# A change to a kernel

A Trainium2 kernel in Tile. Each change is traced through the code before it is run; then its result is given, and at the end why.

## The inputs

From the reference program:

~~~python
D_MODEL = 1024
BATCH = 1
SEQ = 256
DEPTH = 2
N_MIXERS = 4
HEAD_DIM = 64
N_HEADS_GROUP = D_MODEL // (N_MIXERS * HEAD_DIM)
GROUP_WIDTH = N_HEADS_GROUP * HEAD_DIM
MIX_WIDTH = N_MIXERS * GROUP_WIDTH
Q_BLK = 128
GRID_W = 64
NA_ROWS = 8
NA_COLS = 16
DIFF_QK_DIM = HEAD_DIM // 2
DIL_PATTERNS = ((128, 1), (512, 4), (2048, 16))
MLA_Q_RANK = D_MODEL // 4
MLA_KV_RANK = D_MODEL // 8
MLA_NOPE = HEAD_DIM
MLA_ROPE = HEAD_DIM // 2
MLA_V = HEAD_DIM
ROPE_THETA = 10000.0
T5_BUCKETS = 32
T5_MAX_DIST = 1024
T5_HEADS = 2 * N_HEADS_GROUP
D_FF = ((8 * D_MODEL + 3 * 256 - 1) // (3 * 256)) * 256
IN_WIDTH = 9 * GROUP_WIDTH + MLA_Q_RANK + MLA_KV_RANK + MLA_ROPE
EPS = 1e-6
SB_HEADS = D_MODEL // HEAD_DIM
SW_Q_HEADS = D_MODEL // HEAD_DIM
SW_KV_HEADS = max(1, SW_Q_HEADS // 8)
SW_GROUP = SW_Q_HEADS // SW_KV_HEADS
SW_IN = (SW_Q_HEADS + 2 * SW_KV_HEADS) * HEAD_DIM
WINDOW = 128
BLOCK = 128
ROPE_THETA_2 = 500000.0
ROT_DIM = HEAD_DIM // 4
N_MIXERS_2 = 2
def setup_inputs(seed=0):
    out = dict(first_inputs(seed))
    for name, value in second_inputs(seed + 1).items():
        if name != "x":
            out[name + "_2"] = value
    return out
def setup_inputs(seed=0):
    import zlib
    import numpy as np
    out = dict(_drawn_inputs(seed))
    spreads = {}
    factors = {'na_rpb': 3.742,
     'mla_q_norm': 8.0,
     'mla_kv_norm': 5.839,
     'norm_gains_2': 2.668,
     'sw_q_gain_2': 8.0,
     'sw_k_gain_2': 8.0,
     'sw_sinks_2': 125.171}
    for name, (base, spread) in spreads.items():
        noise = np.random.default_rng([zlib.crc32(name.encode()), seed]).standard_normal(out[name].shape)
        drawn = base * np.exp(spread * noise) if base else spread * noise
        out[name] = __import__('jax').numpy.asarray(drawn.astype(out[name].dtype))
    for name, factor in factors.items():
        out[name] = (out[name] * factor).astype(out[name].dtype)
    return out
~~~

## The kernel

This version passes the check below. Parts that the changes do not touch are left out, as marked.

~~~python
import math
from contextlib import ExitStack
import numpy as np
import concourse.bass as bass
import concourse.tile as tile
from concourse import mybir
from concourse._compat import with_exitstack
F32 = mybir.dt.float32
F32R = mybir.dt.float32r
BF16 = mybir.dt.bfloat16
I32 = mybir.dt.int32
AF = mybir.ActivationFunctionType
ALU = mybir.AluOpType
PSUM = bass.MemoryType.PSUM
D = 1024
# ... lines 16 to 19 left out
EPS = 1e-6
# ... lines 21 to 23 left out
def weight_units():
    units = []
    def add(key, name, idx, k0, nk, c0, nc):
        units.append((key, name, idx, k0, nk, c0, nc))
    def ffn(tag, gate, up, down):
        def dn(f):
            add((tag, "d", f), down[0], down[1], f, 1, 0, D)
        for part, (name, idx, c) in (("g", gate), ("u", up)):
            for j in range(2):
                add((tag, part, "head", j), name, idx, 4 * j, 4, c, 256)
        for f in range(2, NF):
            add((tag, "g", f), gate[0], gate[1], 0, 8, gate[2] + f * 128, 128)
            if f == 3:
                dn(0)
            add((tag, "u", f), up[0], up[1], 0, 8, up[2] + f * 128, 128)
            if f >= 3:
                dn(f - 2)
        dn(NF - 2)
        dn(NF - 1)
    def qkv(tag, name, idx, qc, kc, vc, first):
        for part in first:
            if part == "v":
                for j in range(2):
                    add((tag, "v", j), name, idx, 4 * j, 4, vc, 256)
            else:
                c = qc if part == "q" else kc
                for j in range(2):
                    add((tag, part, j), name, idx, 0, 8, c + 128 * j, 128)
    for l in range(DEPTH):
        for j in range(4):
            add((("low", l), j), "w_in", (l,), 2 * j, 2, 2304, 416)
        add((("uq", l), 0), "w_uq", (l,), 0, 2, 0, 384)
# ... lines 56 to 62 stand in the diff
    for i in range(DEPTH):
        n = "ffn_w_gate_up_2"
        ffn(("ffn2", i, 0), (n, (i, 0), 0), (n, (i, 0), DFF), ("ffn_w_down_2", (i, 0)))
        if i == 0:
            for g in range(4):
                qkv(("sb", g), "sb_w_in_2", (0,), 256 * g, D + 256 * g, 2 * D + 256 * g, "vqk")
            for k in range(8):
                add((("sbo",), k), "sb_w_out_2", (0,), k, 1, 0, D)
        else:
            for g in (4, 0, 1, 2, 3):
                for j in range(2):
                    add((("sw", g), j), "sw_w_in_2", (0,), 4 * j, 4, 256 * g, 256)
            for k in range(8):
                add((("swo",), k), "sw_w_out_2", (0,), k, 1, 0, D)
        ffn(("ffn2", i, 1), (n, (i, 1), 0), (n, (i, 1), DFF), ("ffn_w_down_2", (i, 1)))
    return units
# ... lines 79 to 96 left out
R_SU = R_MK + 256
# ... lines 98 to 127 left out
def t5_buckets():
    rel = np.arange(-255, 256)
    n = np.abs(rel)
    large = 8 + (np.log(np.maximum(n, 1) / 8) / math.log(128) * 8).astype(np.int64)
    return np.where(rel > 0, 16, 0) + np.where(n < 8, n, np.minimum(large, 15))
def two_pi_parts():
    parts, rest = [], 2 * math.pi
    for _ in range(4):
        m, e = math.frexp(rest)
        part = math.ldexp(math.floor(m * 256), e - 8)
        parts.append(part)
        rest -= part
    parts.append(float(np.float32(rest)))
    return parts
@with_exitstack
def kernel_body(ctx: ExitStack, tc: tile.TileContext, x_in, wst, gains, rows, pos, rpb, t5, cst_in, out):
    nc = tc.nc
    PE, ACT, DVE, POOL = nc.tensor, nc.scalar, nc.vector, nc.gpsimd
    pc = ctx.enter_context(tc.tile_pool(name="const", bufs=1))
    wk = ctx.enter_context(tc.tile_pool(name="work", bufs=2))
    pp = ctx.enter_context(tc.tile_pool(name="psum", bufs=4, space=PSUM))
    units = weight_units()
    chunks = []
    at = 0
    slot = []
    for c0 in range(0, len(units), UNITS_PER_CHUNK):
        group = units[c0:c0 + UNITS_PER_CHUNK]
# ... lines 155 to 157 left out
            o += u[4] * u[6]
        chunks.append((at, o))
        at += 128 * o
    index = {u[0]: n for n, u in enumerate(units)}
# ... lines 162 to 167 stand in the diff
        t = wk.tile([128, n], F32, name="raw", tag="raw", bufs=RAW_BUFS)
        nc.sync.dma_start(out=t, in_=wst[off:off + 128 * n].rearrange("(p n) -> p n", p=128))
        raw[c] = t
    def split_piece(n):
        ch, o, w = slot[n]
        while done["load"] <= min(ch + RAW_BUFS - 1, len(chunks) - 1):
            load_chunk(done["load"])
            done["load"] += 1
        hi = wk.tile([128, w], F32R, name="wh", tag="wh", bufs=W_BUFS)
        lo = wk.tile([128, w], F32R, name="wl", tag="wl", bufs=W_BUFS)
        src = raw[ch][:, o:o + w]
        ACT.activation(out=hi, in_=src, func=AF.Copy)
        DVE.tensor_tensor(out=lo, in0=src, in1=hi.bitcast(F32), op=ALU.subtract)
        split[n] = (hi, lo)
        if n + 1 == len(slot) or slot[n + 1][0] != ch:
            del raw[ch]
    def ahead(n):
        while done["split"] <= min(n, len(units) - 1):
            split_piece(done["split"])
            done["split"] += 1
    def unit(key):
# ... lines 189 to 204 stand in the diff
    identb = pc.tile([128, 128], BF16, name="identb")
    bias_d = pc.tile([128, 4, 384], F32, name="bias_d")
    bias_c = pc.tile([128, 4, 384], F32, name="bias_c")
# ... lines 208 to 230 stand in the diff
        while gain_n[0] <= min(n, 10):
            t = wk.tile([128, D], F32, name="gb", tag="gb", bufs=2)
            POOL.dma_start(out=t, in_=gains[gain_n[0]:gain_n[0] + 1, :].broadcast_to([128, D]))
            gain_t[gain_n[0]] = t
            gain_n[0] += 1
    def x_rstd(i):
        ss = small(2, "ss")
        for j in range(2):
# ... lines 239 to 247 stand in the diff
        for j in range(2):
            xn = wk.tile([128, 512], F32, name="xn", tag="p", bufs=3)
            sl = slice(j * 512, (j + 1) * 512)
            DVE.scalar_tensor_tensor(out=xn, in0=x[:, i, sl], scalar=r, in1=gain_t[n][:, sl], op0=ALU.mult, op1=ALU.mult)
# ... lines 252 to 263 left out
    def finish(i, banks, scale, nxt):
        for j in range(2):
            residual(i, j, banks[i][j], scale)
        if nxt == 4:
            r = x_rstd(i)
            for j in range(2):
                sl = slice(j * 512, (j + 1) * 512)
                DVE.scalar_tensor_tensor(out=x[:, i, sl], in0=x[:, i, sl], scalar=r, in1=gain_t[4][:, sl], op0=ALU.mult, op1=ALU.mult)
            nxt = 5
        if nxt is not None:
            norm_pre(nxt, i)
        else:
            for j in range(2):
                sl = slice(j * 512, (j + 1) * 512)
                nc.sync.dma_start(out=out[0, i * 128:(i + 1) * 128, sl], in_=x[:, i, sl])
    def residual(i, j, ps, scale=None):
        sl = slice(j * 512, (j + 1) * 512)
        if scale is None:
            DVE.tensor_tensor(out=x[:, i, sl], in0=ps, in1=x[:, i, sl], op=ALU.add)
        else:
            DVE.scalar_tensor_tensor(out=x[:, i, sl], in0=ps, scalar=scale, in1=x[:, i, sl], op0=ALU.mult, op1=ALU.add)
    def mm3(ps, lh, ll, rh, rl, first, last):
        PE.matmul(ps, lhsT=lh, rhs=rh, start=first, stop=False)
        PE.matmul(ps, lhsT=ll, rhs=rh, start=False, stop=False)
        PE.matmul(ps, lhsT=lh, rhs=rl, start=False, stop=last)
    def gemm_a(key, ps):
        wh, wl = unit(key)
        for k in range(8):
            sl = slice(k * 128, (k + 1) * 128)
            mm3(ps, wh[:, sl], wl[:, sl], hh[:, :, k, :], hl[:, :, k, :], k == 0, k == 7)
            if k == 3:
                yield
        free(key)
        yield
    def gemm_b(keys, outs, n, nk, tiles=(0, 1)):
        for i in tiles:
            for u, key in enumerate(keys):
                wh, wl = unit(key)
                for kk in range(nk):
                    k = u * nk + kk
                    sl = slice(kk * n, (kk + 1) * n)
                    mm3(outs[i], hh[:, i, k, :], hl[:, i, k, :], wh[:, sl], wl[:, sl], k == 0, k == 7)
# ... lines 306 to 340 stand in the diff
    def act_tiles():
        return (wk.tile([128, 256], F32R, name="ah", tag="ah", bufs=8),
                wk.tile([128, 256], F32R, name="al", tag="al", bufs=8))
    def drain(gen):
        for _ in gen:
            pass
    def ffn(tag, scale, nxt):
        if tag == ("ffn", 0):
            load_hank(1)
        acts = {}
        heads = [gbank("gu") for _ in range(2)]
        for i in range(2):
            for part, c in (("g", 0), ("u", 256)):
# ... lines 354 to 359 stand in the diff
            ACT.activation(out=sg, in_=heads[i][:, 0:256], func=AF.Silu)
            DVE.tensor_tensor(out=sg, in0=heads[i][:, 256:512], in1=sg, op=ALU.mult)
            sgs.append(sg)
        order = [(tag, "d", f) for f in range(NF)]
        down = rows_steps(order, lambda c: acts.get(c), scale, nxt)
        def steps(n):
            for _ in range(n):
                next(down, None)
        for f in range(2, NF):
            ps = gbank("gu")
            drain(gemm_a((tag, "g", f), ps[:, 0:256]))
            if f == 2:
# ... lines 372 to 375 left out
                for g in range(2):
                    acts[g] = act_tiles()
                    hilo(pt[:, g * 256:(g + 1) * 256], *acts[g])
# ... lines 379 to 385 left out
            DVE.tensor_tensor(out=sg, in0=ps[:, 256:512], in1=sg, op=ALU.mult)
            acts[f] = act_tiles()
            hilo(sg, *acts[f])
            if 3 <= f < NF - 1:
# ... lines 390 to 425 stand in the diff
                                     scalar=1e30 if start is None else start,
                                     op0=ALU.add, op1=ALU.min, accum_out=mn[:, b:b + 1])
            ACT.activation(out=p[:, sl], in_=t[:, sl], func=AF.Exp, scale=-1.0, bias=mn[:, b:b + 1],
                           accum_out=sm[:, b:b + 1])
    HALVES = (slice(0, 256), slice(256, 512))
    def transposed_p(p, n):
        ps = gbank("pT")
        return ps
    na_t, hanks = {}, {}
    def load_hank(l):
        hanks[l] = []
        for h in range(4):
            t = wk.tile([128, 6, 64], F32, name="hank", tag="cat", bufs=4)
            for rl in range(2):
                POOL.dma_start(out=t[(1 - rl) * 64:(2 - rl) * 64],
                               in_=bass.AP(rpb.tensor, rpb.offset + ((l * 4 + h) * 15 + 5 - rl) * 127,
# ... lines 442 to 452 left out
    def first_attention(l, nxt):
        marks = {}
        vt, qt, kt = {}, {}, {}
# ... lines 456 to 461 stand in the diff
                    yield from gemm_a((("mix", l, m), part, j), ps[:, j * 256:(j + 1) * 256])
                t = wk.tile([128, 2, 256], F32, name="qk", tag="qk", bufs=6)
# ... lines 464 to 478 stand in the diff
        def all_fill():
            yield from qkv_fill(1, 32.0 ** -0.5)
            yield from qkv_fill(0, 0.125)
            yield from qkv_fill(2, 0.125)
            yield from out_fill()
        fill = Filler(all_fill())
# ... lines 485 to 488 left out
        def low(i):
            ps = dbank("low")
            for u, key in enumerate(lows):
                wh, wl = unit(key)
                for kk in range(2):
                    k = 2 * u + kk
                    sl = slice(kk * 416, (kk + 1) * 416)
                    mm3(ps[:, 0:416], hh[:, i, k, :], hl[:, i, k, :], wh[:, sl], wl[:, sl], k == 0, k == 7)
                if i == 1:
                    free(key)
            ss = small(2, "ss")
            jk = wk.tile([128, 512], F32, name="junk", tag="t", bufs=3)
# ... lines 501 to 509 stand in the diff
            DVE.scalar_tensor_tensor(out=c[:, 256:384], in0=ps[:, 256:384], scalar=r[:, 1:2],
                                     in1=row[:, R_MK + 128 * l:R_MK + 128 * (l + 1)], op0=ALU.mult, op1=ALU.mult)
            kc = wk.tile([128, 4, 96], F32, name="kcat", tag="cat", bufs=4)
            t = wk.tile([128, 2, 2, 16], F32, name="rt", tag="rt2", bufs=1)
            src = ps[:, 384:416].rearrange("p (a b) -> p a b", a=2)
            for j in range(2):
                cs = cst[:, C_RK + 32 * i + 16 * j:C_RK + 32 * i + 16 * j + 16].unsqueeze(1).to_broadcast([128, 2, 16])
                DVE.tensor_tensor(out=t[:, j], in0=src, in1=cs, op=ALU.mult)
            def four(ap):
                return ap.unsqueeze(1).to_broadcast([128, 4, 16])
            POOL.tensor_tensor(out=kc[:, :, 64:80], in0=four(t[:, 0, 0, :]), in1=four(t[:, 1, 1, :]), op=ALU.subtract)
            POOL.tensor_tensor(out=kc[:, :, 80:96], in0=four(t[:, 0, 1, :]), in1=four(t[:, 1, 0, :]), op=ALU.add)
            kcat.append(kc)
# ... lines 523 to 528 left out
        def up(i):
            ps = dbank("uq")
            wh, wl = unit((("uq", l), 0))
            for k in range(2):
                sl = slice(k * 384, (k + 1) * 384)
                mm3(ps[:, 0:384], cqh[:, i, k, :], cql[:, i, k, :], wh[:, sl], wl[:, sl], k == 0, k == 1)
            p2 = dbank("ukv")
            vh, vl = unit((("ukv", l), 0))
            mm3(p2, cqh[:, i, 2, :], cql[:, i, 2, :], vh, vl, True, True)
            if i == 1:
                free((("uq", l), 0))
                free((("ukv", l), 0))
            q3 = ps[:, 0:384].rearrange("p (h d) -> p h d", h=4)
            qc = wk.tile([128, 4, 96], F32, name="qcat", tag="cat", bufs=4)
            ACT.activation(out=qc[:, :, 0:64], in_=q3[:, :, 0:64], func=AF.Copy, scale=96.0 ** -0.5)
            t = wk.tile([128, 2, 4, 2, 16], F32, name="rtq", tag="rtq", bufs=1)
            for j in range(2):
                cs = cst[:, C_RQ + 32 * i + 16 * j:C_RQ + 32 * i + 16 * j + 16]
                cs = cs.unsqueeze(1).unsqueeze(1).to_broadcast([128, 4, 2, 16])
                DVE.tensor_tensor(out=t[:, j], in0=q3[:, :, 64:96].rearrange("p h (a b) -> p h a b", a=2), in1=cs, op=ALU.mult)
            POOL.tensor_tensor(out=qc[:, :, 64:80], in0=t[:, 0, :, 0, :], in1=t[:, 1, :, 1, :], op=ALU.subtract)
            POOL.tensor_tensor(out=qc[:, :, 80:96], in0=t[:, 0, :, 1, :], in1=t[:, 1, :, 0, :], op=ALU.add)
            k3 = p2.rearrange("p (h d) -> p h d", h=4)
            ACT.activation(out=kcat[i][:, :, 0:64], in_=k3[:, :, 0:64], func=AF.Copy)
            DVE.tensor_copy(out=v3[:, i].rearrange("p (h d) -> p h d", h=4), in_=k3[:, :, 64:128])
            qcat.append(qc)
        def cat_t(cat, store, hp):
            ps = gbank("tp")
            for h in range(2):
                for i in range(2):
                    o = (2 * h + i) * 128
                    PE.transpose(ps[0:96, o:o + 128], cat[i][:, 2 * hp + h, :], ident)
            t = wk.tile([128, 2, 256], F32, name="qk", tag="qk", bufs=6)
# ... lines 562 to 568 stand in the diff
        up(0)
        low_t(1, c1)
        fill(2)
        up(1)
        if l == 0:
            prepare_more()
        fill(3)
        for hp in range(2):
            cat_t(qcat, qt, hp)
            cat_t(kcat, kt, hp)
            fill(1)
        vt[3] = v3
        state = {}
        def scores(m, h, c=None):
            ps = gbank("s")
            for i in range(2):
                if m == 3:
                    q, k, pr = qt[3, h // 2][:, h % 2], kt[3, h // 2][:, h % 2], slice(0, 96)
                elif c is None:
                    q, k, pr = qt[m][:, h // 2], kt[m][:, h // 2], slice((h % 2) * 64, (h % 2) * 64 + 64)
                else:
                    o = (h % 2) * 64 + 32 * c
                    q, k, pr = qt[m][:, h // 2], kt[m][:, h // 2], slice(o, o + 32)
                PE.matmul(ps[:, i * 256:(i + 1) * 256], lhsT=q[pr, i * 128:(i + 1) * 128], rhs=k[pr, :], start=True, stop=True)
            p = wk.tile([128, 512], F32, name="p", tag="p", bufs=3)
            mn, sm, rc = small(2, "mn"), small(2, "sm"), small(2, "rc")
            if m == 3:
                DVE.tensor_reduce(out=mn, in_=ps.rearrange("p (a b) -> p a b", a=2), axis=mybir.AxisListType.X, op=ALU.max)
                DVE.tensor_scalar(out=mn, in0=mn, scalar1=-1.0, scalar2=None, op0=ALU.mult)
# ... lines 598 to 620 left out
        def plain_head(m, h):
# ... lines 622 to 631 left out
            def s3():
# ... lines 633 to 637 left out
                for kk in range(2):
                    PE.matmul(ps[o:o + 64, 0:256], lhsT=vt[m][:, kk, h * 64:(h + 1) * 64], rhs=pt[:, kk * 256:(kk + 1) * 256],
                              start=kk == 0, stop=kk == 1)
                if h % 2 == 1:
                    a = act_tiles()
                    hilo(ps[:, 0:256], *a)
                    mix[base + h // 2] = a
            return s1, s2, s3
        def diff_head(h):
            def s1():
                fill.until(("qkv", 1))
                p0, r0 = scores(1, h, 0)
                for i in range(2):
                    DVE.tensor_scalar(out=p0[:, HALVES[i]], in0=p0[:, HALVES[i]], scalar1=r0[:, i:i + 1], scalar2=None, op0=ALU.mult)
                fill()
                p1, r1 = scores(1, h, 1)
                DVE.tensor_scalar(out=r1, in0=r1, scalar1=lam[:, l:l + 1], scalar2=-1.0, op0=ALU.mult, op1=ALU.mult)
                for i in range(2):
                    DVE.scalar_tensor_tensor(out=p0[:, HALVES[i]], in0=p1[:, HALVES[i]], scalar=r1[:, i:i + 1],
                                             in1=p0[:, HALVES[i]], op0=ALU.mult, op1=ALU.add)
# ... lines 658 to 660 left out
            def s3():
                pt = state.pop((1, h))
                if h == 0:
                    state[1, "o"] = dbank("o1")
                ps = state[1, "o"]
                for i in range(2):
                    for kk in range(2):
                        PE.matmul(ps[:, i * 256 + h * 64:i * 256 + (h + 1) * 64],
                                  lhsT=pt[:, (kk * 2 + i) * 128:(kk * 2 + i + 1) * 128],
                                  rhs=vt[1][:, kk, h * 64:(h + 1) * 64], start=kk == 0, stop=kk == 1)
                if h == 3:
                    sq = wk.tile([128, 512], F32, name="sq", tag="t", bufs=3)
# ... lines 673 to 680 stand in the diff
                                      in1=r.unsqueeze(2).to_broadcast([128, 8, 64]), op=ALU.mult)
                    POOL.tensor_tensor(out=on3, in0=on3, in1=row[:, R_SU + 64 * l:R_SU + 64 * (l + 1)].unsqueeze(1).to_broadcast([128, 8, 64]),
                                       op=ALU.mult)
                    state[1, "on"] = on
            return s1, s2, s3
        def diff_out():
# ... lines 687 to 691 left out
            for j in range(2):
                a = act_tiles()
                hilo(ps[:, j * 256:(j + 1) * 256], *a)
                mix[2 + j] = a
        def nothing():
            pass
        tasks = [plain_head(3, h) for h in range(4)] + [diff_head(h) for h in range(4)]
        tasks += [plain_head(0, h) for h in range(2)]
        last = plain_head(0, 1)
        s1, s2, s3 = tasks[-1]
        def s3b():
            s3()
# ... lines 704 to 710 stand in the diff
        mix = [None] * 8
        ACT.preload_act_table_set("natural_log_exp_and_others")
        def group(g):
            ps = dbank("v")
            keys = [(("sb", g), "v", j) for j in range(2)]
            gen = gemm_b(keys, [ps[:, 0:256], ps[:, 256:512]], 256, 4)
            yield next(gen)
            yield next(gen)
            if g == 0:
                yield "tile0"
            yield from gen
            t = wk.tile([128, 2, 256], F32, name="v", tag="v", bufs=3)
            ACT.activation(out=t.rearrange("p a b -> p (a b)"), in_=ps, func=AF.Copy)
            vt[g] = t
            for part, store in (("q", qt), ("k", kt)):
                ps = dbank(part)
                for j in range(2):
                    yield from gemm_a((("sb", g), part, j), ps[:, j * 256:(j + 1) * 256])
                t = wk.tile([128, 2, 256], F32, name="qk", tag="qk", bufs=6)
                ACT.activation(out=t.rearrange("p a b -> p (a b)"), in_=ps, func=AF.Copy,
                               scale=0.125 if part == "q" else 1.0)
                store[g] = t
            yield ("qkv", g)
        def out_fill():
            yield from rows_steps([(("sbo",), k) for k in range(8)], lambda c: mix[c], None, nxt)
            yield "out"
        def all_fill():
            for g in range(4):
                yield from group(g)
            yield from out_fill()
# ... lines 741 to 746 stand in the diff
            o = (h % 2) * 64
            pr = slice(o, o + 64)
            def s1():
                fill.until(("qkv", g))
                q, k = qt[g][:, h // 2], kt[g][:, h // 2]
                ps = gbank("z")
                PE.matmul(ps[:, 0:384], lhsT=identb, rhs=maskb, start=True, stop=False)
                PE.matmul(ps[:, 0:256], lhsT=k[pr, 0:128], rhs=q[pr, :], start=False, stop=False)
                PE.matmul(ps[:, 256:384], lhsT=k[pr, 128:256], rhs=q[pr, 128:256], start=False, stop=True)
                a = wk.tile([128, 384], F32, name="az", tag="t", bufs=3)
                ACT.activation(out=a, in_=ps[:, 0:384], func=AF.Abs)
                ACT.activation(out=a, in_=a, func=AF.Exp, scale=-1.0)
                ACT.activation(out=a, in_=a, func=AF.Ln, bias=1.0)
                sp = wk.tile([128, 384], F32, name="sp", tag="p", bufs=3)
                DVE.scalar_tensor_tensor(out=sp, in0=ps[:, 0:384], scalar=0.0, in1=a, op0=ALU.max, op1=ALU.add)
                state[n] = (ps, sp)
            def s2():
                ps, sp = state[n]
                nu, no = cst[:, C_NU:C_NU + 128], cst[:, C_NU:C_NU + 1].to_broadcast([128, 128])
                PE.matmul(ps[:, 0:256], lhsT=nu, rhs=sp[:, 0:256], start=False, stop=False, skip_group_check=True)
                PE.matmul(ps[:, 128:256], lhsT=no, rhs=sp[:, 256:384], start=False, stop=False, skip_group_check=True)
                PE.matmul(ps[:, 256:384], lhsT=nu, rhs=sp[:, 256:384], start=False, stop=True, skip_group_check=True)
                w = wk.tile([128, 384], F32, name="w", tag="pt", bufs=2)
                ACT.activation(out=w, in_=ps[:, 0:384], func=AF.Exp)
                state[n] = w
            def s3():
                w = state.pop(n)
                if h % 2 == 0:
                    state["o"] = gbank("o")
                ps = state["o"]
                PE.matmul(ps[pr, 0:256], lhsT=vt[g][:, 0, h * 64:(h + 1) * 64], rhs=w[:, 0:256], start=True, stop=False)
                PE.matmul(ps[pr, 128:256], lhsT=vt[g][:, 1, h * 64:(h + 1) * 64], rhs=w[:, 256:384], start=False, stop=True)
                if h % 2 == 1:
                    a = act_tiles()
# ... lines 781 to 787 stand in the diff
        mix = [None] * 8
        kT = []
        vv = []
        def normed(ps, heads, gcol, name):
            n = 2 * heads
            sq = wk.tile([128, 2, heads, 64], F32, name="sq", tag="t", bufs=3)
# ... lines 794 to 801 stand in the diff
            y3 = y.rearrange("p i h d -> p (i h) d")
            POOL.tensor_tensor(out=y3, in0=y3, in1=row[:, gcol:gcol + 64].unsqueeze(1).to_broadcast([128, n, 64]), op=ALU.mult)
            for i in range(2):
                y16 = y[:, i, :, 0:16].rearrange("p h (a b) -> p h a b", a=2)
                t = wk.tile([128, 2, heads, 2, 8], F32, name="rts", tag="rtq", bufs=1)
                for j in range(2):
                    POOL.tensor_tensor(out=t[:, j], in0=y16, in1=rope[:, i, j].unsqueeze(1).unsqueeze(1).to_broadcast([128, heads, 2, 8]), op=ALU.mult)
                POOL.tensor_tensor(out=y[:, i, :, 0:8], in0=t[:, 0, :, 0, :], in1=t[:, 1, :, 1, :], op=ALU.subtract)
                POOL.tensor_tensor(out=y[:, i, :, 8:16], in0=t[:, 0, :, 1, :], in1=t[:, 1, :, 0, :], op=ALU.add)
            return y
        def transposed(y):
# ... lines 813 to 817 left out
            t = wk.tile([128, 2, 256], F32, name="qk", tag="qk", bufs=6)
            ACT.activation(out=t.rearrange("p a b -> p (a b)"), in_=ps, func=AF.Copy)
            return t
        def kv_fill():
            ps = dbank("kv")
            gen = gemm_b([(("sw", 4), j) for j in range(2)], [ps[:, 0:256], ps[:, 256:512]], 256, 4)
            yield next(gen)
            yield next(gen)
            yield "tile0"
            yield from gen
            ps3 = ps.rearrange("p (i c) -> p i c", i=2)
            v = wk.tile([128, 2, 128], F32, name="v", tag="v", bufs=3)
            ACT.activation(out=v, in_=ps3[:, :, 128:256], func=AF.Copy)
# ... lines 831 to 833 left out
            POOL.tensor_copy(out=k4.rearrange("p i (h c) d -> p (i h) c d", c=2),
                             in_=y.rearrange("p i h d -> p (i h) d").unsqueeze(2).to_broadcast([128, 4, 2, 64]))
            kT.append(k4)
        def q_fill(g):
            ps = dbank("q")
            yield from gemm_b([(("sw", g), j) for j in range(2)], [ps[:, 0:256], ps[:, 256:512]], 256, 4)
            qn[g] = normed(ps.rearrange("p (i h d) -> p i h d", i=2, h=4), 4, R_QG, "q")
            yield ("q", g)
        def out_fill():
            yield
            yield
            yield from rows_steps([(("swo",), k) for k in range(8)], lambda c: mix[c], None, nxt)
            yield "out"
        def all_fill():
            yield from kv_fill()
            for g in range(4):
                yield from q_fill(g)
            yield from out_fill()
        def q_ready(g):
            if g < 4 and g not in qT:
                fill.until(("q", g))
                qT[g] = transposed(qn.pop(g))
# ... lines 856 to 861 stand in the diff
        state = {}
        WID = (slice(0, 256), slice(256, 384))
        def head(n):
            g, h = divmod(n, 4)
            o = (h % 2) * 64
            pr = slice(o, o + 64)
            kv = n // 8
            def s1():
                q_ready(g)
                q, k = qT[g][:, h // 2], kT[0][:, kv]
                ps = gbank("s")
                PE.matmul(ps[:, 0:256], lhsT=q[pr, 128:256], rhs=k[pr, :], start=True, stop=True)
                PE.matmul(ps[:, 256:384], lhsT=q[pr, 0:128], rhs=k[pr, 0:128], start=True, stop=True)
                t = wk.tile([128, 384], F32, name="t", tag="t", bufs=3)
                p = wk.tile([128, 384], F32, name="p", tag="p", bufs=3)
                mn, sm, rc, es = small(2, "mn"), small(2, "sm"), small(2, "rc"), small(2, "es")
                softmax_rows(ps, WID, t, mn, p, sm, [cst[:, C_SW:C_SW + 256], cst[:, C_SW + 256:C_SW + 384]],
                             start=nsink[:, n:n + 1])
                ACT.activation(out=es, in_=mn, func=AF.Exp, bias=row[:, R_SI + n:R_SI + n + 1])
                DVE.tensor_tensor(out=sm, in0=sm, in1=es, op=ALU.add)
                DVE.reciprocal(out=rc, in_=sm)
                for b in range(2):
                    DVE.tensor_scalar(out=p[:, WID[b]], in0=p[:, WID[b]], scalar1=rc[:, b:b + 1], scalar2=None, op0=ALU.mult)
                state[n] = p
                if h == 3:
                    q_ready(g + 1)
            def s2():
                p = state[n]
                ps = gbank("pT")
                for c, src in enumerate((256, 0, 128)):
                    PE.transpose(ps[:, c * 128:(c + 1) * 128], p[:, src:src + 128], ident)
                pt = wk.tile([128, 384], F32, name="pt", tag="pt", bufs=2)
                ACT.activation(out=pt, in_=ps[:, 0:384], func=AF.Copy)
                state[n] = pt
            def s3():
                pt = state.pop(n)
                if h % 2 == 0:
                    state["o"] = gbank("o")
                ps = state["o"]
                v = vv[0]
                PE.matmul(ps[pr, 0:256], lhsT=v[:, 0, kv * 64:kv * 64 + 64], rhs=pt[:, 0:256], start=True, stop=False)
                PE.matmul(ps[pr, 128:256], lhsT=v[:, 1, kv * 64:kv * 64 + 64], rhs=pt[:, 256:384], start=False, stop=True)
                if h % 2 == 1:
                    a = act_tiles()
# ... lines 906 to 912 stand in the diff
        for h in range(4):
            t = wk.tile([128, 384], F32, name="hank", tag="t", bufs=3)
            POOL.dma_start(out=t, in_=bass.AP(t5.tensor, t5.offset + (h0 + h) * 511, [[1, 128], [1, 384]]))
            ps = gbank("flip")
            PE.matmul(ps[:, 0:384], lhsT=flip, rhs=t, start=True, stop=True)
            if add is None:
                ACT.activation(out=dst[:, h], in_=ps[:, 0:384], func=AF.Copy)
# ... lines 920 to 926 stand in the diff
        ACT.dma_start(out=cst, in_=cst_in[:, 0:C_END])
        POOL.dma_start(out=row, in_=rows.broadcast_to([128, R_END]))
        load_hank(0)
        ahead(3)
# ... lines 931 to 934 left out
    def prepare_more():
        pi = pc.tile([128, 2], I32, name="pi")
        POOL.dma_start(out=pi, in_=pos)
        extra = []
        for c in (C_LC, C_SB):
            t = wk.tile([128, 384], F32, name="extra", tag="p", bufs=3)
            POOL.dma_start(out=t, in_=cst_in[:, c:c + 384])
# ... lines 942 to 944 left out
        DVE.tensor_copy(out=maskb, in_=extra[1])
        DVE.tensor_copy(out=identb, in_=ident)
        DVE.tensor_scalar(out=nsink, in0=row[:, R_SI:R_SI + 16], scalar1=-1.0, scalar2=None, op0=ALU.mult)
        DVE.tensor_scalar(out=row[:, R_QG:R_QG + 64], in0=row[:, R_QG:R_QG + 64], scalar1=0.125, scalar2=None, op0=ALU.mult)
        for l in range(DEPTH):
            li = 0.8 - 0.6 * math.exp(-0.3 * l)
            v = row[:, R_LA + 128 * l:R_LA + 128 * (l + 1)].rearrange("p (a b d) -> p a b d", a=2, b=2)
            pr = pc.tile([128, 2, 32], F32, name=f"lp{l}")
            DVE.tensor_tensor(out=pr, in0=v[:, :, 0, :], in1=v[:, :, 1, :], op=ALU.mult)
            s2 = pc.tile([128, 2], F32, name=f"ls{l}")
# ... lines 955 to 958 left out
            sl = slice(R_SU + 64 * l, R_SU + 64 * (l + 1))
            DVE.tensor_scalar(out=row[:, sl], in0=row[:, sl], scalar1=1.0 - li, scalar2=None, op0=ALU.mult)
        pf = pc.tile([128, 2], F32, name="pf")
        DVE.tensor_copy(out=pf, in_=pi)
# ... lines 963 to 966 left out
        magic = 1.5 * 2.0 ** 23
# ... lines 968 to 989 left out
        for n, (f, args, nxt) in enumerate(stages[:STAGES]):
            f(*args, nxt if n + 1 < STAGES else None)
def layout(inputs):
    a = {k: np.asarray(v) for k, v in inputs.items()}
    parts = []
# ... lines 995 to 997 left out
        for _, name, idx, k0, nk, c, n in us[c0:c0 + UNITS_PER_CHUNK]:
            w = a[name][idx][k0 * 128:(k0 + nk) * 128, c:c + n]
            cols.append(w.reshape(nk, 128, n).transpose(1, 0, 2).reshape(128, nk * n))
        parts.append(np.concatenate(cols, axis=1).reshape(-1))
# ... lines 1002 to 1034 left out
~~~

## The check

Each version is built for the chip and then run in the instruction-level simulator with its race detector on. The run must end, and the outputs must be finite and agree with the reference within bounds. A version can fail by a data race, a semaphore race, a deadlock, NaN or inf, wrong values, a read of memory that it has not written, or a refusal by the build. The simulator fills memory that was never written with NaN and refuses most reads of bytes that still belong to an earlier tile. Tile gives a tile its slot at its first write; tiles of one tag take their slots in the order in which the code first writes them, while other ready work may be reordered; a deadlock over slots is found when the kernel is built.

## Change 1, to the kernel above

~~~diff
--- before.py
+++ after.py
@@ -56,7 +56,7 @@
         add((("ukv", l), 0), "w_ukv", (l,), 0, 1, 0, 512)
         for m in (1, 0, 2):
             b = 768 * m
-            qkv(("mix", l, m), "w_in", (l,), b, b + 256, b + 512, "qkv")
+            qkv(("mix", l, m), "w_in", (l,), b, b + 256, b + 512, "vqk")
         for k in (6, 7, 2, 3, 0, 1, 4, 5):
             add((("wo", l), k), "w_o", (l,), k, 1, 0, D)
         ffn(("ffn", l), ("w_gate", (l,), 0), ("w_up", (l,), 0), ("w_down", (l,)))
@@ -162,6 +162,7 @@
     raw = {}
     split = {}
     done = {"load": 0, "split": 0}
+    held = [False]
     RAW_BUFS, W_BUFS, LIVE = 3, 7, 6
     def load_chunk(c):
         off, n = chunks[c]
@@ -189,16 +190,18 @@
         n = index[key]
         ahead(n)
         return split[n]
+    def pump(n=99):
+        while n and not held[0] and len(split) < LIVE and done["split"] < len(units):
+            ahead(done["split"])
+            n -= 1
     def free(key):
         del split[index[key]]
-        while len(split) < LIVE and done["split"] < len(units):
-            ahead(done["split"])
+        pump()
     cst = pc.tile([128, C_END], F32, name="cst")
     row = pc.tile([128, R_END], F32, name="row")
     x = pc.tile([128, 2, D], F32, name="x")
     hh = pc.tile([128, 2, 8, 128], F32R, name="hh")
     hl = pc.tile([128, 2, 8, 128], F32R, name="hl")
-    mhalf = pc.tile([128, 8], F32, name="mhalf")
     ident = cst[:, C_ID:C_ID + 128]
     flip = cst[:, C_FL:C_FL + 128]
     maskb = pc.tile([128, 384], BF16, name="maskb")
@@ -208,23 +211,29 @@
     lam = pc.tile([128, 2], F32, name="lam")
     rope = pc.tile([128, 2, 2, 8], F32, name="rope")
     def small(w, name):
-        return wk.tile([128, w], F32, name=name, tag=name, bufs=4)
+        return wk.tile([128, w], F32, name=name, tag=name, bufs=3)
     def gbank(name):
         return pp.tile([128, 512], F32, name=name, tag="g", bufs=4)
     def dbank(name):
         return pp.tile([128, 512], F32, name=name, tag="d", bufs=4)
     def bc(ap, shape):
         return ap.to_broadcast(shape)
-    def rstd_of(v, w):
-        y = small(8, "ry")
-        POOL.tensor_tensor(out=y[:, :w], in0=v, in1=mhalf[:, :w], op=ALU.pow)
-        t = small(8, "rt")
-        DVE.tensor_tensor(out=t[:, :w], in0=y[:, :w], in1=y[:, :w], op=ALU.mult)
-        DVE.tensor_tensor(out=t[:, :w], in0=t[:, :w], in1=v, op=ALU.mult)
-        DVE.tensor_scalar(out=t[:, :w], in0=t[:, :w], scalar1=-0.5, scalar2=1.5, op0=ALU.mult, op1=ALU.add)
-        z = small(8, "rz")
-        DVE.tensor_tensor(out=z[:, :w], in0=y[:, :w], in1=t[:, :w], op=ALU.mult)
-        return z[:, :w]
+    def rsqrt(v, w, div, name):
+        h, i, y = small(8, "rh"), wk.tile([128, 8], I32, name="ri", tag="ri", bufs=2), small(8, name)
+        h, i, y = h[:, :w], i[:, :w], y[:, :w]
+        magic = 0x5F3759DF + (int(round(math.log2(div))) // 2 << 23)
+        DVE.tensor_scalar(out=i, in0=v.bitcast(I32), scalar1=1, scalar2=None, op0=ALU.logical_shift_right)
+        DVE.tensor_scalar(out=y.bitcast(I32), in0=i, scalar1=-1.0, scalar2=float(magic), op0=ALU.mult, op1=ALU.add)
+        DVE.tensor_scalar(out=h, in0=v, scalar1=-0.5 / div, scalar2=None, op0=ALU.mult)
+        t = small(8, "rt")[:, :w]
+        for _ in range(3):
+            if w == 1:
+                DVE.scalar_tensor_tensor(out=t, in0=y, scalar=h, in1=y, op0=ALU.mult, op1=ALU.mult)
+            else:
+                DVE.tensor_tensor(out=t, in0=y, in1=y, op=ALU.mult)
+                DVE.tensor_tensor(out=t, in0=t, in1=h, op=ALU.mult)
+            DVE.scalar_tensor_tensor(out=y, in0=t, scalar=1.5, in1=y, op0=ALU.add, op1=ALU.mult)
+        return y
     gain_t = {}
     gain_n = [0]
     def gains_to(n):
@@ -239,9 +248,8 @@
             jk = wk.tile([128, 512], F32, name="junk", tag="t", bufs=3)
             ACT.activation(out=jk, in_=x[:, i, j * 512:(j + 1) * 512], func=AF.Square, accum_out=ss[:, j:j + 1])
         v = small(1, "sv")
-        DVE.tensor_tensor(out=v, in0=ss[:, 0:1], in1=ss[:, 1:2], op=ALU.add)
-        DVE.tensor_scalar(out=v, in0=v, scalar1=1.0 / D, scalar2=EPS, op0=ALU.mult, op1=ALU.add)
-        return rstd_of(v, 1)
+        DVE.tensor_scalar(out=v, in0=ss[:, 0:1], scalar1=ss[:, 1:2], scalar2=EPS * D, op0=ALU.add, op1=ALU.add)
+        return rsqrt(v, 1, D, "rx")
     xns = {}
     def norm_pre(n, i):
         r = x_rstd(i)
@@ -306,35 +314,46 @@
                 if i == 1:
                     free(key)
                 yield
-    def rows_product(key, ah, al, banks, tiles=(0, 1), first=False, last=False):
+    def rows_product(key, ah, al, banks, i, first=False, last=False, halves=(0, 1)):
         wh, wl = unit(key)
-        for i in tiles:
-            tk = slice(i * 128, (i + 1) * 128)
-            for j in range(2):
-                sl = slice(j * 512, (j + 1) * 512)
-                mm3(banks[i][j], ah[:, tk], al[:, tk], wh[:, sl], wl[:, sl], first, last)
-        if 1 in tiles:
+        tk = slice(i * 128, (i + 1) * 128)
+        for j in halves:
+            sl = slice(j * 512, (j + 1) * 512)
+            mm3(banks[i][j], ah[:, tk], al[:, tk], wh[:, sl], wl[:, sl], first, last)
+        if i == 1 and 1 in halves:
             free(key)
+    SKEW = 5
     def rows_steps(keys, acts, scale, nxt):
         banks = [[dbank("o") for _ in range(2)] for _ in range(2)]
         n = len(keys)
-        for c in range(n - 3):
+        def ready(c):
             while acts(c) is None:
+                yield "wait"
+        for c in range(n - SKEW):
+            yield from ready(c)
+            for i in range(2):
+                rows_product(keys[c], *acts(c), banks, i, first=c == 0)
                 yield
-            for i in range(2):
-                rows_product(keys[c], *acts(c), banks, (i,), first=c == 0)
-                yield
-        for i in range(2):
-            for c in range(n - 3, n):
-                while acts(c) is None:
-                    yield
-                rows_product(keys[c], *acts(c), banks, (i,), last=c == n - 1)
-                yield
-            if i == 0:
-                finish(0, banks, scale, nxt)
+        for c in range(n - SKEW, n - 1):
+            yield from ready(c)
+            rows_product(keys[c], *acts(c), banks, 0)
+            yield
+        rows_product(keys[n - SKEW], *acts(n - SKEW), banks, 1)
+        yield
+        yield from ready(n - 1)
+        rows_product(keys[n - 1], *acts(n - 1), banks, 0, last=True)
+        yield
+        held[0] = True
+        finish(0, banks, scale, nxt)
+        for c in range(n - SKEW + 1, n - 2):
+            rows_product(keys[c], *acts(c), banks, 1)
+        for j in range(2):
+            for c in (n - 2, n - 1):
+                rows_product(keys[c], *acts(c), banks, 1, last=c == n - 1, halves=(j,))
         if nxt is not None:
             norm_post(0)
         finish(1, banks, scale, nxt)
+        held[0] = False
     def hilo(src, hi, lo):
         ACT.activation(out=hi, in_=src, func=AF.Copy)
         DVE.tensor_tensor(out=lo, in0=src, in1=hi.bitcast(F32), op=ALU.subtract)
@@ -354,6 +373,7 @@
                 drain(gemm_b([(tag, part, "head", j) for j in range(2)], {i: heads[i][:, c:c + 256]}, 256, 4, (i,)))
             if i == 0:
                 norm_post(1)
+                pump()
         sgs = []
         for i in range(2):
             sg = wk.tile([128, 256], F32, name="sg", tag="sg", bufs=2)
@@ -390,36 +410,41 @@
                 steps(2)
                 acts.pop(f - 4, None)
         drain(down)
-    def pipeline(tasks, fill, after=None):
+    def pipeline(tasks, fill, rate, lag=1):
         n = len(tasks)
-        for t in range(n + 2):
+        fill.rate = rate
+        for t in range(n + 2 * lag):
             if t < n:
                 tasks[t][0]()
             fill()
-            if 0 <= t - 1 < n:
-                tasks[t - 1][1]()
+            if 0 <= t - lag < n:
+                tasks[t - lag][1]()
             fill()
-            if 0 <= t - 2 < n:
-                tasks[t - 2][2]()
+            if 0 <= t - 2 * lag < n:
+                tasks[t - 2 * lag][2]()
             fill()
     class Filler:
         def __init__(self, gen):
             self.gen = gen
             self.seen = set()
+            self.credit = 0.0
+            self.rate = 1.0
         def step(self):
-            try:
-                v = next(self.gen)
-                if v is not None:
-                    self.seen.add(v)
-                return True
-            except StopIteration:
-                return False
-        def __call__(self, n=1):
-            for _ in range(n):
-                self.step()
+            v = next(self.gen, "end")
+            if v == "end":
+                return None
+            if v is not None:
+                self.seen.add(v)
+            return v != "wait"
+        def __call__(self, n=None):
+            self.credit = min(self.credit + (self.rate if n is None else n), 3.0)
+            while self.credit >= 1.0:
+                self.credit -= 1.0
+                if not self.step():
+                    break
         def until(self, mark):
             while mark not in self.seen:
-                assert self.step(), mark
+                assert self.step() is not None, mark
     def softmax_rows(ps, widths, t, mn, p, sm, bias, start=None):
         for b, (sl, bb) in enumerate(zip(widths, bias)):
             DVE.tensor_tensor_reduce(out=t[:, sl], in0=ps[:, sl], in1=bb, scale=-1.0,
@@ -456,6 +481,11 @@
         mix = {k: None for k in range(8)}
         na = na_t[l]
         def qkv_fill(m, scale):
+            ps = dbank("v")
+            yield from gemm_b([(("mix", l, m), "v", j) for j in range(2)], [ps[:, 0:256], ps[:, 256:512]], 256, 4)
+            t = wk.tile([128, 2, 256], F32, name="v", tag="v", bufs=3)
+            ACT.activation(out=t.rearrange("p a b -> p (a b)"), in_=ps, func=AF.Copy)
+            vt[m] = t
             for part, store in (("q", qt), ("k", kt)):
                 ps = dbank(part)
                 for j in range(2):
@@ -464,15 +494,10 @@
                 ACT.activation(out=t.rearrange("p a b -> p (a b)"), in_=ps, func=AF.Copy,
                                scale=scale if part == "q" else 1.0)
                 store[m] = t
-            ps = dbank("v")
-            yield from gemm_b([(("mix", l, m), "v", j) for j in range(2)], [ps[:, 0:256], ps[:, 256:512]], 256, 4)
-            t = wk.tile([128, 2, 256], F32, name="v", tag="v", bufs=3)
-            ACT.activation(out=t.rearrange("p a b -> p (a b)"), in_=ps, func=AF.Copy)
-            vt[m] = t
             yield ("qkv", m)
         def out_fill():
             while mix[2] is None:
-                yield
+                yield "wait"
             order = (6, 7, 2, 3, 0, 1, 4, 5)
             yield from rows_steps([(("wo", l), k) for k in order], lambda c: mix[order[c]], None, nxt)
             yield "out"
@@ -501,9 +526,9 @@
             ACT.activation(out=jk[:, 0:256], in_=ps[:, 0:256], func=AF.Square, accum_out=ss[:, 0:1])
             ACT.activation(out=jk[:, 256:384], in_=ps[:, 256:384], func=AF.Square, accum_out=ss[:, 1:2])
             v = small(2, "sw")
-            DVE.tensor_scalar(out=v[:, 0:1], in0=ss[:, 0:1], scalar1=1.0 / 256, scalar2=EPS, op0=ALU.mult, op1=ALU.add)
-            DVE.tensor_scalar(out=v[:, 1:2], in0=ss[:, 1:2], scalar1=1.0 / 128, scalar2=EPS, op0=ALU.mult, op1=ALU.add)
-            r = rstd_of(v, 2)
+            DVE.tensor_scalar(out=v[:, 0:1], in0=ss[:, 0:1], scalar1=EPS * 256, scalar2=None, op0=ALU.add)
+            DVE.tensor_scalar(out=v[:, 1:2], in0=ss[:, 1:2], scalar1=2.0, scalar2=EPS * 256, op0=ALU.mult, op1=ALU.add)
+            r = rsqrt(v, 2, 256, "rl")
             c = wk.tile([128, 384], F32, name="cqn", tag="p", bufs=3)
             DVE.scalar_tensor_tensor(out=c[:, 0:256], in0=ps[:, 0:256], scalar=r[:, 0:1],
                                      in1=row[:, R_MQ + 256 * l:R_MQ + 256 * (l + 1)], op0=ALU.mult, op1=ALU.mult)
@@ -562,7 +587,9 @@
             ACT.activation(out=t[0:96].rearrange("p a b -> p (a b)"), in_=ps[0:96, :], func=AF.Copy)
             store[3, hp] = t
         c0 = low(0)
+        fill(2)
         norm_post(1)
+        pump()
         c1 = low(1)
         low_t(0, c0)
         fill(2)
@@ -673,8 +700,8 @@
                     ACT.activation(out=sq, in_=ps, func=AF.Square)
                     ss = small(8, "ss8")
                     DVE.tensor_reduce(out=ss, in_=sq.rearrange("p (a d) -> p a d", d=64), axis=mybir.AxisListType.X, op=ALU.add)
-                    DVE.tensor_scalar(out=ss, in0=ss, scalar1=1.0 / 64, scalar2=EPS, op0=ALU.mult, op1=ALU.add)
-                    r = rstd_of(ss, 8)
+                    DVE.tensor_scalar(out=ss, in0=ss, scalar1=EPS * 64, scalar2=None, op0=ALU.add)
+                    r = rsqrt(ss, 8, 64, "r8")
                     on = wk.tile([128, 512], F32, name="on", tag="p", bufs=3)
                     on3 = on.rearrange("p (a d) -> p a d", d=64)
                     DVE.tensor_tensor(out=on3, in0=ps.rearrange("p (a d) -> p a d", d=64),
@@ -704,7 +731,7 @@
             diff_out()
         tasks[-1] = (s1, s2, s3b)
         tasks += [plain_head(0, h) for h in range(2, 4)] + [plain_head(2, h) for h in range(4)]
-        pipeline(tasks, fill)
+        pipeline(tasks, fill, 0.7)
         fill.until("out")
     def stick(nxt):
         vt, qt, kt = {}, {}, {}
@@ -741,6 +768,7 @@
         fill = Filler(all_fill())
         fill.until("tile0")
         norm_post(1)
+        pump()
         state = {}
         def head(n):
             g, h = divmod(n, 4)
@@ -781,7 +809,7 @@
                     hilo(ps[:, 0:256], *a)
                     mix[n // 2] = a
             return s1, s2, s3
-        pipeline([head(n) for n in range(16)], fill)
+        pipeline([head(n) for n in range(16)], fill, 0.87)
         fill.until("out")
     def window(nxt):
         qT, qn = {}, {}
@@ -794,8 +822,8 @@
             ACT.activation(out=sq, in_=ps, func=AF.Square)
             ss = small(8, "ss8")
             DVE.tensor_reduce(out=ss[:, 0:n], in_=sq.rearrange("p i h d -> p (i h) d"), axis=mybir.AxisListType.X, op=ALU.add)
-            DVE.tensor_scalar(out=ss[:, 0:n], in0=ss[:, 0:n], scalar1=1.0 / 64, scalar2=EPS, op0=ALU.mult, op1=ALU.add)
-            r = rstd_of(ss[:, 0:n], n)
+            DVE.tensor_scalar(out=ss[:, 0:n], in0=ss[:, 0:n], scalar1=EPS * 64, scalar2=None, op0=ALU.add)
+            r = rsqrt(ss[:, 0:n], n, 64, "r8")
             y = wk.tile([128, 2, heads, 64], F32, name="qn", tag="p", bufs=3)
             for i in range(2):
                 DVE.tensor_tensor(out=y[:, i], in0=ps[:, i], in1=r[:, i * heads:(i + 1) * heads].unsqueeze(2).to_broadcast([128, heads, 64]), op=ALU.mult)
@@ -856,6 +884,7 @@
         fill = Filler(all_fill())
         fill.until("tile0")
         norm_post(1)
+        pump()
         fill.until(("q", 1))
         kT[0] = transposed(kT[0])
         q_ready(0)
@@ -906,7 +935,7 @@
                     hilo(ps[:, 0:256], *a)
                     mix[n // 2] = a
             return s1, s2, s3
-        pipeline([head(n) for n in range(16)], fill)
+        pipeline([head(n) for n in range(16)], fill, 0.35)
         fill.until("out")
     nsink = pc.tile([128, 16], F32, name="nsink")
     def toeplitz(dst, h0, add):
@@ -920,7 +949,6 @@
             else:
                 DVE.tensor_tensor(out=dst[:, h], in0=ps[:, 0:384], in1=add, op=ALU.add)
     def prepare():
-        DVE.memset(mhalf, -0.5)
         nc.sync.dma_start(out=x[:, 0], in_=x_in[0, 0:128, :])
         ACT.dma_start(out=x[:, 1], in_=x_in[0, 128:256, :])
         gains_to(1)
~~~

### Trace

1. The hunks, in order.
 - `weight_units`: mixer pieces go from "qkv" to "vqk".
 - `held`, `pump`, `free`: prefetch of split weights (tags "wh", "wl", 7 slots) can be paused.
 - `mhalf` is removed; `small` drops from 4 slots to 3.
 - `rsqrt` replaces `rstd_of`: new tags rh, ri, rx, rl, r8, with rt reused.
 - `x_rstd`, `low`, the diff head and `normed` pass sums instead of means.
 - `rows_product` and `rows_steps`: `SKEW = 5`, halves, "d" banks.
 - `ffn` gets a `pump()`; `pipeline` and `Filler` get rates and credit.
 - `qkv_fill` computes v first.
 - `first_attention` gets `fill(2)` before `norm_post(1)`; the stick and window stages get `pump()` and rates.

2. Piece order against use. `"vqk"` lists v0, v1, q0, q1, k0, k1. `qkv_fill` now runs `gemm_b` on the v keys, then q, then k. The host `layout` walks `us`, taken from the same tuple list by its field names. Within a mixer, use order and storage order agree.

3. Numbers in `rsqrt`. For D=1024, `int(round(math.log2(div))) // 2 << 23` groups as (10 // 2) << 23, an exponent shift of 5, which is sqrt(1024)=32. For 256 it is 4 (16), for 64 it is 3 (8). The guess is about sqrt(div)/sqrt(v). With `h = -0.5 v/div`, the update y·(1.5 + h·y²) converges to 1/sqrt(v/div). For the second MLA column, (2·ss+256·EPS)/256 = ss/128+EPS, as before. For D, (ss0+ss1+EPS·D)/D matches too.

4. Does the integer part survive the engine? The shift is an instruction of its own on an int32 view; the Trainium skill says logical shifts in raw-bit mode are exact. The multiply-add runs in fp32, where integers are exact only below 2^24. Near 1.6e9 an error of about 64 to 128 mantissa units remains, roughly 1e-5 relative, far below the 3 % error of the guess, and three iterations remove both. The largest magic is about 1.639e9, below 2^31. Sums are non-negative and EPS·div is added, so no zero or negative input arises.

5. New operands and names. `y` is fully written through its int32 view over `:w` before any F32 read; `i`, `h` and `t` are written first as well. With w=1, `scalar=h` is [128,1] as needed. `scalar1=ss[:, 1:2]` with an immediate second scalar is a pointer scalar plus a constant, both fp32. All are SBUF operands on DVE starting at partition 0. The printed code has no remaining use of `mhalf` or `rstd_of`.

6. `small` with three slots. Does any name need four live tiles? `r0` is consumed before `scores(1, h, 1)` makes the second rc. In `head` of the window stage mn, sm, rc and es end inside `s1`. rx, rl and r8 are read right after return. Lines 598–631 are omitted; the printed uses need at most two.

7. `rows_steps` in `ffn`, with NF = 2816/128 = 22. The loop calls `steps(2)` for f=3..20, twice at f=3. f=3 runs c=0 and c=1 on both tiles, f=18 runs c=16, f=19 runs c=17 and c=18 on tile 0, and f=20 runs c=19 and c=20 on tile 0. `acts.pop(f - 4, None)` at f=20 removes 16. Tile 1 later needs 17..21, all still present. `drain` then gives tile 1 c=17, and tile 0 c=21 with last. Tile 1 continues with range(18, 20), then 20 and 21 for j=0, then for j=1. Each bank gets every c once, with first at 0 and last at 21. The pieces held for tile 1 are dn17..dn21, five of seven slots.

8. Freeing with halves. `if i == 1 and 1 in halves` frees 20 and 21 only in the j=1 pass, after the j=0 reads. There is no yield between `held[0] = True` and False, so no foreign code runs in that state, and `unit` still splits on demand through `ahead`. An eight-row output product runs c=0..2 on both tiles, 3..6 on tile 0, 3 on tile 1, 7 on tile 0, then 4, 5 and the halves of 6 and 7: complete.

9. `Filler`. A "wait" returns False and ends a call; exhaustion returns None and trips the assert in `until`. Could `until` spin on "wait" for ever? The ("qkv", m) marks precede every wait in the generator. `until("out")` follows the whole pipeline, when every mix entry is set. No spin.

10. `fill(2)` before `norm_post(1)`: does it read hh tile 1 too early? `gemm_b` yields once per unit inside `for i in tiles`. Credit 2.0 gives two steps: tile 0 with v0, tile 0 with v1. Tile 1 of v starts only at the next `fill(2)`, after `norm_post(1)` and `low_t(0, c0)`. No stale read.

11. The weight slots at that point. `low(0)` frees nothing, since `if i == 1: free(key)`. Live pieces are low0..low3, uq, ukv, then v0, then v1: eight, with W_BUFS = 7. The first write of v1 must wait until low0 is released, and low0's last reader is `low(1)`, written later. Does that reader depend on v1? It needs hh[:, 1] from `norm_post(1)`, whose xn tiles were written earlier, and a "d" bank. That bank's first write follows the "v" bank's, which the v0 matmul makes without v1. With four "d" slots (low(0), v, low(1)) a bank is available, since the residuals release the earlier "o" banks. The matmuls on v1 wait, but the `low(1)` matmuls are ready work that can move ahead, so low0 is released after its tile 1 product. The graph has no cycle. It would jam only if the build kept strict program order on PE or ACT, or on DVE.

12. "qk" has six slots. Before the pipeline nine fill steps run: v 4, q 4, k 1. First writes are qt3,0, kt3,0, qt3,1, kt3,1, q of m=1, then its k. The seventh, q of m=0, comes at step 22, after the scores of mixer 3 at t=0..3. "v" has three slots for v3, vt[1], vt[0], vt[2]; v3 is last read at t=5, before vt[2] is written. Tag "p" around `low(0)` holds two xn and one cqn, exactly three.

13. "d" banks while `o1` is held. `out_fill` returns "wait" until `mix[2]` is set by `diff_out`, which comes after `o1` was read. Only one qkv bank competes.

14. Forecast. The riskiest new access is the eighth split weight piece in seven slots in step 11. It closes because the `low(1)` product that releases low0 does not depend on that piece. The second risk, reading hh tile 1 early, closes at `gemm_b`'s per-unit yield. The arithmetic and the accumulation order check out, so a pass is the likelier outcome, with a slot deadlock as the main alternative.

Verdict before the run: it passes the check (chance of passing: 70 in 100).

### Result

The version deadlocked.

~~~text
DeadlockException: Deadlock detected!
Tile wh_291 (needed by I-293, InstActivation from kernel.py::180) is waiting for a slot of tag 'wh' (without tag= or offset=, a tile's tag is its name) of pool 'work' (bufs=7); all of that tag's slots are held by wh_104, wh_108, wh_114, wh_118, wh_265, wh_269, wh_275.
Tile raw_340 (needed by I-341, InstDMACopy from kernel.py::170) is waiting for a slot of tag 'raw' (without tag= or offset=, a tile's tag is its name) of pool 'work' (bufs=3); all of that tag's slots are held by raw_112, raw_263, raw_273.
If the tiles on a line above must be live at the same time, raise bufs= for their tag or give some of them another tag.
  line 1059, in kernel: with _tile.TileContext(nc) as tc:
~~~

## Trying a fix

The ACT copy I-293, which makes `hi` in `split_piece`, waits for an eighth "wh" slot. The seven holders are four low pieces (wh_104, wh_108, wh_114, wh_118), uq and ukv (wh_265, wh_269) and v0 (wh_275). The added `fill(2)` after `low(0)` asks for v0 and then v1, while `low` frees its keys only at `i == 1`. Step 11 counted these eight but relied on the `low(1)` matmuls overtaking; the build found no such way out. raw_340 is a consequence: raw_112 likely carries v1 and stays held until v1 is split. A repair must leave v1 unsplit until `low(1)` has freed a piece. Shortening that fill keeps the early v work and needs no SBUF, whereas raising `W_BUFS` costs two tiles.

~~~diff
--- before.py
+++ after.py
@@ -588,5 +588,5 @@
             store[3, hp] = t
         c0 = low(0)
-        fill(2)
+        fill(1)
         norm_post(1)
         pump()
~~~

One step asks only for v0, so exactly seven pieces are live when `low(1)` starts. Its first two frees leave five, and `pump` then splits v1 with slots already released in program order, which also lets raw_112 go. The later fills run one step behind, after `norm_post(1)`, and the "qk" order stays safe. The remaining risk is a second fault in the omitted lines, the new row schedule or `rsqrt`, hidden so far by the build error. Chance of passing: 80 in 100.

The patched version passed the check.

The run confirms that asking for v0 alone before `low(1)` ends the slot deadlock; the patched version was not run on a chip. The patch cures the fault for the check and gives up one fill step of early v work. "A repair must leave v1 unsplit" is too strong: an eighth slot through `W_BUFS` would also serve, if SBUF has room. That raw_112 carries v1 rests on left-out lines.

## Why change 1 failed

The deciding rule, from the check's description and the message: a tile gets its slot at its first write, and when all slots of its tag are held, the next tile waits for a release. `LIVE` limits only `pump`; `ahead`, which `unit` calls, has no such limit and splits in list order.

Before the change `norm_post(1)` and `low(1)` followed `low(0)` with no fill between them, so low pieces were freed before any mixer piece was demanded. The message does not name the edge that kept the later readers of those pieces behind.

On a chip. The build stops while the instructions are being ordered, so no program exists and nothing reaches a chip.

The trace in hindsight. Step 11 found the exact place, "eight, with W_BUFS = 7", and closed it with "the `low(1)` matmuls are ready work that can move ahead, so low0 is released". That was assumed, not shown: those matmuls read tile 1 of `hh`, filled by `norm_post(1)`, which the code writes after the v matmuls on tile 0, and nothing printed shows that the build hoists them past the blocked piece. The run refutes the conclusion that the version closes for the order that the build found. The step's own escape clause, "only if the build kept strict program order on PE or ACT", was left untested yet counted as closed in step 14.

The count should have weighed more in the forecast, since no `free` lies between `low(0)` and the demand for the eighth piece; only a reordering by the build could have saved it. Step 12 also miscounts: the printed fills add up to 2 + 2 + 2 + 3 + 1 + 1 = 11 steps before the pipeline, not nine, and to ten in the patched version. Its order of first writes for "qk" is wrong too: the ninth fill step falls inside `fill(3)`, before any `cat_t`, and it writes q of m=1 on its way to k, so that tile comes before qt3,0. These slips decide nothing here. The calls of `steps(2)` for f=3..20 in step 7, two of them at f=3, hold.

To carry over. When a change moves a prefetch-driven fill earlier, count in code order the pieces that in-order splitting forces live before the first release. If that exceeds the tag's slots, do not close it on the hope that later readers will be hoisted past the blocked work.
